# A change to a kernel

A Trainium2 kernel in Tile. Each change is traced through the code before it is run; then its result is given, and at the end why.

## The inputs

From the reference program:

~~~python
D_MODEL = 1024
BATCH = 1
SEQ = 256
DEPTH = 2
DIFF_QK_DIM = 64
DIFF_V_DIM = 2 * DIFF_QK_DIM
N_DIFF_HEADS = (D_MODEL // 2) // DIFF_V_DIM
DIFF_WIDTH = N_DIFF_HEADS * DIFF_V_DIM
SG_GROUP_DIM = 128
N_SG_GROUPS = (D_MODEL // 2) // SG_GROUP_DIM
SG_WIDTH = N_SG_GROUPS * SG_GROUP_DIM
MIX_WIDTH = DIFF_WIDTH + SG_WIDTH
CHUNK = 128
QK_COLS = N_DIFF_HEADS * 2 * DIFF_QK_DIM
IN_COLS = 2 * QK_COLS + DIFF_WIDTH + 2 * SG_WIDTH
ROPE_THETA = 10000.0
Q_BLOCK = 128
N_EXPERT_GROUPS = 4
EXPERTS_PER_GROUP = 8
N_EXPERTS = N_EXPERT_GROUPS * EXPERTS_PER_GROUP
TOP_K_IN_GROUP = 2
D_EXPERT = 512
DEEPNORM_ALPHA = (2.0 * DEPTH) ** 0.25
DEEPNORM_BETA = (8.0 * DEPTH) ** -0.25
LN_EPS = 1e-5
ADA_SCALE = 0.1
kernel_name = "hymba_diffattn_sgmlp_hmoe_deepnorm"
~~~

The reference program's inputs, by name, type and shape:

~~~text
x: float32 [1, 256, 1024]
c: float32 [1, 1024]
w_ada: float32 [2, 1024, 6144]
b_ada: float32 [2, 6144]
w_in: float32 [2, 1024, 2560]
lambda_q1: float32 [2, 64]
lambda_k1: float32 [2, 64]
lambda_q2: float32 [2, 64]
lambda_k2: float32 [2, 64]
subln_g: float32 [2, 128]
sg_ln_g: float32 [2, 4, 128]
sg_ln_b: float32 [2, 4, 128]
w_spatial: float32 [2, 4, 128, 128]
b_spatial: float32 [2, 4, 128]
w_out: float32 [2, 1024, 1024]
ln1_g: float32 [2, 1024]
ln1_b: float32 [2, 1024]
w_group: float32 [2, 1024, 4]
b_group: float32 [2, 4]
w_router: float32 [2, 4, 1024, 8]
b_router: float32 [2, 4, 8]
w_gate: float32 [2, 32, 1024, 512]
w_up: float32 [2, 32, 1024, 512]
w_down: float32 [2, 32, 512, 1024]
ln2_g: float32 [2, 1024]
ln2_b: float32 [2, 1024]
~~~

## The kernel

This version passes the check below. Parts that the changes do not touch are left out, as marked.

~~~python
import math
from contextlib import ExitStack
import concourse.bass as bass
import concourse.tile as tile
from concourse import mybir
from concourse._compat import with_exitstack
F32 = mybir.dt.float32
BF16 = mybir.dt.bfloat16
I32 = mybir.dt.int32
AF = mybir.ActivationFunctionType
ALU = mybir.AluOpType
AX = mybir.AxisListType
PSUM = bass.MemoryType.PSUM
P = 128
# ... lines 15 to 29 left out
):
    nc = tc.nc
    V, S, G, T = nc.vector, nc.scalar, nc.gpsimd, nc.tensor
    L = w_in.shape[0]
    D = x.shape[2]
    NT = x.shape[1]
    NTC = NT // P
    KD = D // P
    DE = w_gate.shape[3]
    KF = DE // P
    NE = w_gate.shape[1]
    NG = w_group.shape[2]
# ... lines 42 to 53 left out
    const = ctx.enter_context(tc.tile_pool(name="const", bufs=1))
# ... lines 55 to 59 left out
        def tile(shape, dt, tag, name):
            return small_pool.tile(shape, dt, tag=tag, name=name, bufs=2 if tag in TWO else 1)
    rows = ctx.enter_context(tc.tile_pool(name="rows", bufs=1))
    pa = ctx.enter_context(tc.tile_pool(name="pa", bufs=2, space=PSUM))
    py = ctx.enter_context(tc.tile_pool(name="py", bufs=4, space=PSUM))
    pm = ctx.enter_context(tc.tile_pool(name="pm", bufs=2, space=PSUM))
# ... lines 66 to 72 left out
    ADA_COLS = {"s1": (0, 2048), "g1": (2048, 3072), "s2": (3072, 5120), "g2": (5120, 6144)}
    def add_ada(l, part, ks):
        c0, c1 = ADA_COLS[part]
        n = 2048 // (c1 - c0)
        for k in ks:
            add(("ada", l, part, k), w_ada[l].rearrange("(p k) f -> p k f", k=KD)[:, n * k:n * k + n, c0:c1])
    def add_in(l, secs, halves=(0, 1)):
        for s in secs:
            w = w_in[l][:, s * 512:(s + 1) * 512]
            w = w.rearrange("(p k) f -> p k f", k=KD) if l else w.rearrange("(k p) f -> p k f", k=KD)
            for hf in halves:
                add(("in", l, s, hf), w[:, 4 * hf:4 * hf + 4, :])
# ... lines 85 to 102 left out
    def add_experts(l):
# ... lines 104 to 110 left out
        for i, unit in enumerate(UNITS):
            for nm, w in (("gate", w_gate), ("up", w_up)):
                for part in in_parts(i):
                    for place, _, _ in unit:
                        add((nm, l, place, part), of(w, place, KD, part))
            for part in down_parts(i):
                for place, _, _ in unit:
                    add(("down", l, place, part), of(w_down, place, KF, *part))
    Q_, K_, V_, U_, VS_ = 0, 1, 2, 3, 4
    for l in range(L):
        if l == 0:
            for hf in (0, 1):
                add_first(hf)
# ... lines 124 to 131 stand in the diff
            add_ada(l + 1, "s1", range(4))
        add_in(l, [V_])
# ... lines 134 to 142 stand in the diff
    slots = [both[i // 2][:, i % 2 * 2048:i % 2 * 2048 + 2048] for i in range(RING)]
    free = list(range(RING))
    last = []
    def choose(whole):
        pairs = [i for i in free if i ^ 1 in free]
# ... lines 148 to 154 left out
    pos = {"issued": 0, "done": 0}
    later = []
    def pump(limit=RING):
        while pos["issued"] < len(stream) and pos["issued"] - pos["done"] < limit:
            key, src = stream[pos["issued"]]
# ... lines 160 to 178 left out
            v = both[got[0] // 2] if whole else slots[got[0]]
            if len(src.shape) == 4:
                v = v.rearrange("p (k s f) -> p k s f", s=src.shape[2], f=src.shape[3])
            else:
                v = v.rearrange("p (k f) -> p k f", f=src.shape[2])[:, 0:src.shape[1], :]
            for d, s_ in [(v[:, j], src[:, j]) for j in range(2)] if len(src.shape) == 4 else [(v, src)]:
# ... lines 185 to 193 stand in the diff
            free.extend(slot_of.pop(key))
            pos["done"] += 1
        pump()
    class Work:
        def __init__(self, name, sizes):
            self.stack, self.sizes, self.name = ExitStack(), sizes, name
            self.pool = self.stack.enter_context(tc.tile_pool(name=name, bufs=1))
        def tile(self, shape, dt, tag, name, bufs=None):
            return self.pool.tile(shape, dt, tag=tag, name=f"{name}_{self.name}", bufs=bufs or self.sizes.get(tag, 1))
# ... lines 203 to 208 left out
    X = const.tile([P, NTC, KD, P], F32, name="X")
    fp = front_pool(0)
    xin = fp.tile([P, NTC, D], F32, tag="hT", name="xin")
    def Xn(tci, half=None):
        v = X[:, tci] if half is None else X[:, tci, :, half * 64:(half + 1) * 64]
        return v.rearrange("t k p -> t p k")
    badac = const.tile([P, L, 6, KD], F32, name="badac")
    cos = const.tile([P, NTC, 32], F32, name="cos")
    sin = const.tile([P, NTC, 32], F32, name="sin")
    bad0 = fp.tile([2 * KD, P], F32, tag="zv", name="bad0")
    nc.sync.dma_start(bad0, b_ada[0, 0:2 * D].rearrange("(r p) -> r p", p=P))
# ... lines 220 to 226 stand in the diff
                    compare_op=ALU.not_equal, fill=1.0)
    identb = const.tile([P, P], BF16, name="identb")
    V.tensor_copy(identb, ident)
    minus = const.tile([P, P], BF16, name="minus")
    V.tensor_scalar_mul(minus, ident, -1.0)
# ... lines 232 to 248 left out
    def dma(dst, src):
        later.append((dst, src))
    lncol = const.tile([P, 4, L, KD], F32, name="lncol")
    assert L == 2
# ... lines 253 to 256 left out
    V.tensor_tensor(pick, ident[:, 0:32], ident[:, 64:96], op=ALU.add)
    V.tensor_tensor(pick3, pick, ident[:, 96:128], op=ALU.add)
    rws = const.tile([NROW, 1], F32, name="rws")
    G.memset(rws, ALPHA)
    for r in (R_LN2G + L - 1, R_LN2B + L - 1):
# ... lines 262 to 265 left out
    sublnc = const.tile([P, L], F32, name="sublnc")
    selg = const.tile([P, 2], F32, name="selg")
    selh = const.tile([P, 2], F32, name="selh")
    for i in range(2):
        V.tensor_tensor(selh[:, i:i + 1], ident[:, 32 * i:32 * i + 1], ident[:, 64 + 32 * i:65 + 32 * i], op=ALU.add)
    for i in range(2):
        V.tensor_tensor(selg[:, i:i + 1], ident[:, 64 * i:64 * i + 1], ident[:, 64 * i + 32:64 * i + 33], op=ALU.add)
    wrs = [const.tile([P, KD, NG + NE], F32, name=f"wr{l}") for l in range(L)]
    lam = const.tile([P, L], F32, name="lam")
# ... lines 275 to 277 left out
    def load_spatial(l, fp):
        wsp = fp.tile([P, 4, P], F32, tag="wT", name=f"wsp{l}")
        if l == 0:
            dma(wsp, w_spatial[l].rearrange("g t s -> t g s"))
# ... lines 282 to 284 left out
    def spatial_T(l, fp):
        wsp = stage.pop(("w", l))
        G.affine_select(wsp, wsp, pattern=[[0, 4], [-1, P]], base=0, channel_multiplier=1,
                        compare_op=ALU.is_ge, fill=0.0)
        ps = pm.tile([P, 4, P], F32, tag="m", name=f"wTps{l}")
        for g in range(4):
            T.transpose(ps[:, g, :], wsp[:, g, :], ident)
        S.copy(wsp, ps)
# ... lines 293 to 298 stand in the diff
        V.memset(rw, 0.0)
        dma(rw[R_LN1G:R_LN1G + L], ln1_g)
        dma(rw[R_LN1B:R_LN1B + L], ln1_b)
        dma(rw[R_LN2G:R_LN2G + L], ln2_g)
        dma(rw[R_LN2B:R_LN2B + L], ln2_b)
        dma(rw[R_ADA:R_ADA + 2 * L], b_ada.rearrange("l (h s d) -> (l h) s d", h=2, s=3)[:, 2, :])
        dma(rw[R_SG:R_SG + L, 0:512], sg_ln_g.rearrange("l g f -> l (g f)"))
        dma(rw[R_SG:R_SG + L, 512:1024], sg_ln_b.rearrange("l g f -> l (g f)"))
        dma(rw[R_BS:R_BS + 1], b_spatial.rearrange("(o l) g t -> o (l g t)", o=1))
        dma(sublnc, subln_g.rearrange("l (p o) -> p l o", o=1))
        rb = rw[R_RT:R_RT + 1, 0:L * (NG + NE)].rearrange("o (l n) -> o l n", l=L)
        dma(rb[:, :, 0:NG], b_group.rearrange("(o l) g -> o l g", o=1))
        dma(rb[:, :, NG:], b_router.rearrange("(o l) g e -> o l (g e)", o=1))
        gst = fp.tile([1, 2, 2, L * 64], F32, tag="gr", name="lamst")
        lst = [gst[:, i] for i in range(2)]
        for i, w in enumerate((lambda_q1, lambda_k1, lambda_q2, lambda_k2)):
            dma(lst[i // 2][:, i % 2, :], w.rearrange("(o l) f -> o (l f)", o=1))
        stage["lam"] = lst
        load_spatial(0, fp)
        for i, w in enumerate((ln1_g, ln1_b, ln2_g, ln2_b)):
            dma(lncol[:, i], w.rearrange("l (p k) -> p l k", k=KD))
        copies = []
        def reorder(l, rg, rr):
            G.tensor_copy(wrs[l][:, :, 0:NG], rg)
            G.tensor_copy(wrs[l][:, :, NG:].rearrange("p k (g e) -> p g k e", g=NG), rr)
        for l in range(L):
            st = fp.tile([P, 3 * P], F32, tag="aT", name=f"rst{l}")
            rg = st[:, 0:KD * NG].rearrange("p (k g) -> p k g", g=NG)
            dma(rg, w_group[l].rearrange("(p k) g -> p k g", k=KD))
            rr = st[:, P:P + KD * NE].rearrange("p (g k e) -> p g k e", g=NG, e=EG)
            dma(rr, w_router[l].rearrange("g (p k) e -> p g k e", k=KD))
            copies.append(lambda l=l, rg=rg, rr=rr: reorder(l, rg, rr))
        return copies
    def setup_compute():
        lst = stage.pop("lam")
        sm = const.tile([1, 2, L], F32, name="lamsm")
        for i in range(2):
            V.tensor_tensor(lst[i][:, 0, :], lst[i][:, 0, :], lst[i][:, 1, :], op=ALU.mult)
            V.tensor_reduce(sm[:, i, :], lst[i][:, 0, :].rearrange("o (l f) -> o l f", l=L), axis=AX.X, op=ALU.add)
        ex = const.tile([1, 2, L], F32, name="lamex")
        S.activation(ex, sm, AF.Exp)
        lr = const.tile([1, L], F32, name="lamrow")
        V.tensor_tensor(lr, ex[:, 1, :], ex[:, 0, :], op=ALU.subtract)
        for l in range(L):
            V.tensor_scalar_add(lr[:, l:l + 1], lr[:, l:l + 1], -lam_init(l))
        stage["lr"] = lr
    def setup_lambda():
        lr = stage.pop("lr")
        ps = pm.tile([P, 512], F32, tag="m", name="lamps")
        T.matmul(ps[:, 0:L], onec[0:1, :].to_broadcast([1, P]), lr, start=True, stop=True)
        V.tensor_copy(lam, ps[:, 0:L])
    def scale_rows(fp):
# ... lines 351 to 353 left out
        V.tensor_copy(four, ident[0:NROW, 0:32].unsqueeze(1).to_broadcast([NROW, 4, 32]))
# ... lines 355 to 374 left out
    S.preload_act_table_set(LNEXP)
    modc = const.tile([P, L, 4, KD], F32, name="modc")
    def ada_add(l, first, raw):
        src = 0 if first == 0 else 3
        V.tensor_tensor(modc[:, l, first:first + 2, :], raw, badac[:, l, src:src + 2, :], op=ALU.add)
    def ada_sum(l, part, folded, meanwhile=None):
        ps = pa.tile([P, 512], F32, tag="a", name=f"ada{l}_{part}")
        if folded:
            for j in range(4):
                T.matmul(ps[32 * j:32 * j + 32], onec.to_broadcast([P, 32]),
                         held["ada", l, part, 0][:, 0, j * 512:(j + 1) * 512], start=True, stop=folded == KD)
            done(("ada", l, part, 0))
        for k in range(folded, KD):
            for j in range(4):
                T.matmul(ps[32 * j:32 * j + 32], cs(k), held["ada", l, part, k][:, 0, j * 512:(j + 1) * 512],
                         start=(k == 0), stop=(k == KD - 1))
            done(("ada", l, part, k))
            if meanwhile:
                meanwhile(k)
        return ps
    def first_sum(cc, meanwhile=None):
        ps = pm.tile([P, 512], F32, tag="m", name=f"first{cc}")
# ... lines 397 to 406 left out
    def first_cols(cc, ps, pool, meanwhile=None):
        r = pool.tile([P, 512], F32, tag="t2", name=f"firstr{cc}")
        S.copy(r, ps)
        if meanwhile:
            meanwhile()
        tp = pm.tile([P, 512], F32, tag="m", name="firstT")[:, 0:8].rearrange("p (k s) -> p k s", s=2)
# ... lines 413 to 417 left out
    def ada_cols(l, first, ps, pool, tps=None):
        r = pool.tile([P, 512], F32, tag="t2", name=f"adar{l}_{first}")
        S.copy(r, ps)
        raw = small.tile([P, 2, KD], F32, tag="adaraw", name=f"adaraw{l}_{first}")
        for k0 in (0, 4):
            tp = (tps or pm).tile([64, 4, 2, 2, 32], F32, tag="s" if tps else "m", name="adaT")
            for k in range(4):
                T.transpose(tp[:, k].rearrange("p w h c -> p (w h c)"), r[:, k0 + k::KD], ident)
            for h in range(2):
                V.tensor_copy(raw[64 * h:64 * h + 64, :, k0:k0 + 4].rearrange("p w k -> p k w"),
                              tp[:, :, :, h, 0])
# ... lines 429 to 435 stand in the diff
                if k == 0:
                    yield V.tensor_scalar_mul(acc[:, c], w[:, c], csl[:, k:k + 1])
                else:
                    yield V.scalar_tensor_tensor(acc[:, c], w[:, c], csl[:, k:k + 1], acc[:, c],
                                                 op0=ALU.mult, op1=ALU.add)
            if k:
                done(("ada", l, part, k))
    def gate_sum(l, part, which, ps=None):
        if ps is None:
            ps = pa.tile([P, 512], F32, tag="a", name=f"gate{l}_{part}")
            for i in range(2):
                spread(ps[64 * i:64 * i + 32], R_ADA + 2 * l + which // 3, i * 512, 512, True, False)
            ks = range(0, KD // 2, 2)
        else:
            ks = range(KD // 2, KD, 2)
        for k in ks:
            w = held["ada", l, part, k // 2]
            for i in range(2):
                for j in range(2):
                    p0 = 64 * i + 32 * j
                    T.matmul(ps[p0:p0 + 32], cs(k + j), w[:, j, i * 512:(i + 1) * 512],
                             start=(k == 0 and j == 1), stop=(k == KD - 2))
            done(("ada", l, part, k // 2))
        return ps
    def gate_copy(l, which, ps, pool, tag="t2"):
        r = pool.tile([P, 512], F32, tag=tag, name=f"gr{l}_{which}")
        S.copy(r, ps)
        return r
    def gate_finish(full, r):
        for h in range(2):
            ps2 = pm.tile([P, 512], F32, tag="m", name="gtps")
            T.matmul(ps2, selg[:, h:h + 1].to_broadcast([P, P]), r, start=True, stop=True)
            S.activation(full[:, h * 512:(h + 1) * 512], ps2, AF.Identity, bias=onec)
    def rescale_step(h, r, op):
        ps = pm.tile([P, 512], F32, tag="m", name="rsps")
        spread(ps, r, h * 512, 512, True, True)
        for tci in range(NTC):
# ... lines 473 to 477 left out
    def affine_cols(l, sub):
        gc = small.tile([P, KD], F32, tag=f"gc{sub}", name=f"gc{l}_{sub}")
        bc = small.tile([P, KD], F32, tag=f"bc{sub}", name=f"bc{l}_{sub}")
        sh, sc = modc[:, l, 2 * sub, :], modc[:, l, 2 * sub + 1, :]
        V.tensor_scalar_add(gc, sc, 1.0)
        g, b = (lncol[:, 0, l], lncol[:, 1, l]) if sub else (lncol[:, 2, l - 1], lncol[:, 3, l - 1])
        V.tensor_tensor(bc, b, gc, op=ALU.mult)
        V.tensor_tensor(bc, bc, sh, op=ALU.add)
        V.tensor_tensor(gc, gc, g, op=ALU.mult)
        return gc, bc
    def rstd_of(dst, v, scale, shape, nm, meanwhile=None):
        ve = small.tile(shape, F32, tag="rs_v" + nm, name="rsv")
        V.tensor_scalar(ve, v, scale, EPS, op0=ALU.mult, op1=ALU.add)
        y = small.tile(shape, F32, tag="rs_y" + nm, name="rsy")
        S.activation(y, ve, AF.Ln)
        S.activation(y, y, AF.Exp, scale=-0.5)
# ... lines 494 to 505 left out
        V.tensor_tensor(dst, y, t, op=ALU.mult)
# ... lines 507 to 512 left out
    def normalise(tci):
        st = small.tile([P, 2, 6], F32, tag="bnst", name="bnst")
        flat = X[:, tci].rearrange("t k p -> t (k p)")
        for h in range(2):
            V.bn_stats(st[:, h, :], flat[:, h * 512:(h + 1) * 512])
        mu, rs = mean_rstd(st)
        V.tensor_scalar(flat, flat, mu, rs, op0=ALU.subtract, op1=ALU.mult)
    def normalise_psum(tci, ps, st):
        mu, rs = mean_rstd(st)
        nm = small.tile([P, 1], F32, tag="nm", name="nm")
        V.scalar_tensor_tensor(nm, mu, -1.0, rs, op0=ALU.mult, op1=ALU.mult)
        S.activation(Xn(tci, 1), ps[1].rearrange("t (p k) -> t p k", k=KD), AF.Identity, scale=rs, bias=nm)
        V.tensor_scalar(Xn(tci, 0), ps[0].rearrange("t (p k) -> t p k", k=KD), mu, rs,
                        op0=ALU.subtract, op1=ALU.mult)
    def transpose_X(pool, tag, tci, kk):
        ps = pool.tile([P, 4, P], F32, tag=tag, name="hTps")
        for k in range(4):
            T.transpose(ps[:, k, :], X[:, tci, kk + k, :], ident)
        return ps
    def make_hT(dst_k, gc, bc, tci, early=None, both=True):
        for kk in range(0, KD, 4):
            ps = early.pop((tci, kk)) if early else transpose_X(pm, "m", tci, kk)
            for i in range(4):
                k = kk + i
                dst = dst_k(k)[:, tci * P:(tci + 1) * P]
                if kk == 0 and both:
                    V.tensor_scalar(dst, ps[:, i, :], gc[:, k:k + 1], bc[:, k:k + 1], op0=ALU.mult, op1=ALU.add)
                else:
                    S.activation(dst, ps[:, i, :], AF.Identity, scale=gc[:, k:k + 1], bias=bc[:, k:k + 1])
    def mixing(l, fp, y_prev, sts):
        hT = fp.tile([P, KD, NT], F32, tag="hT", name="hT")
        def section(l, s, tci):
            ps = pa.tile([P, 512], F32, tag="a", name=f"sec{l}_{s}_{tci}")
            for k in range(KD):
                T.matmul(ps, hT[:, k, tci * P:(tci + 1) * P], held["in", l, s, k // 4][:, k % 4, :],
# ... lines 548 to 551 left out
        def half_section(s, tci, hf, ps):
            for k in range(4 * hf, 4 * hf + 4):
                T.matmul(ps, hT[:, k, tci * P:(tci + 1) * P], held["in", 0, s, hf][:, k % 4, :],
# ... lines 555 to 557 left out
        def half_hT(hf):
            for tci in range(NTC):
                ps = early.pop((tci, 4 * hf))
                for i in range(4):
                    k = 4 * hf + i
                    dst, sh, sc = hT[:, k, tci * P:(tci + 1) * P], modc[:, 0, 0, k:k + 1], modc[:, 0, 1, k:k + 1]
                    if i % 2:
                        S.activation(dst, ps[:, i, :], AF.Identity, scale=sc, bias=sh)
                    else:
                        V.tensor_scalar(dst, ps[:, i, :], sc, sh, op0=ALU.mult, op1=ALU.add)
        if l > 0:
            gc, bc = affine.pop(l)
# ... lines 570 to 580 stand in the diff
                     for s, pool, tag in ((Q_, pa, "a"), (K_, py, "s")) for tci in range(NTC)]
            (_, _, q0), (_, _, q1), (_, _, k0), (_, _, k1) = tiles
            for s, tci, ps in tiles[:3]:
                half_section(s, tci, 0, ps)
            fsum = first_sum(1)
            def rest_of_k1():
                half_section(K_, 1, 0, k1)
            first_cols(1, fsum, fp, rest_of_k1)
            half_hT(1)
            half_section(Q_, 0, 1, q0)
            for tci in range(NTC):
                G.tensor_scalar_mul(X[:, tci], X[:, tci], ALPHA)
        qk = fp.tile([P, 2, H, NT], F32, tag="qk", name="qk")
        rq = {}
        def rope(ps, which, tci):
# ... lines 596 to 604 left out
            V.tensor_tensor(a[:, :, 0, :], a[:, :, 0, :], b[:, :, 0, :], op=ALU.subtract)
            V.tensor_tensor(a[:, :, 1, :], a[:, :, 1, :], b[:, :, 1, :], op=ALU.add)
            rq[which, tci] = a.rearrange("t m h f -> t (m h f)")
        def qk_T(which, tci):
            a = rq.pop((which, tci))
            ps = pm.tile([P, H, P], F32, tag="m", name="qkTps")
            for h in range(H):
                T.transpose(ps[:, h, :], a[:, h * P:(h + 1) * P], ident)
            S.copy(qk[:, which, :, tci * P:(tci + 1) * P], ps)
        zv = fp.tile([P, NTC, 512], F32, tag="zv", name="zv")
        def vs_part(tci):
            ps = section(l, VS_, tci)
            S.activation(zv[:, tci, :], ps, AF.Gelu)
        def vs_stats():
            mv = small.tile([P, NTC, 4, 2], F32, tag="sgmv", name="sgmv")
            for tci in range(NTC):
                for g in range(4):
                    st = small.tile([P, 6], F32, tag="sgst", name="sgst")
                    V.bn_stats(st, zv[:, tci, g * P:(g + 1) * P])
                    V.bn_aggr(mv[:, tci, g, :], st)
# ... lines 625 to 628 left out
        def vs_norm(mv, rs):
            for tci in range(NTC):
                for g in range(4):
                    z = zv[:, tci, g * P:(g + 1) * P]
                    V.tensor_scalar(z, z, mv[:, tci, g, 0:1], rs[:, tci, g:g + 1], op0=ALU.subtract, op1=ALU.mult)
            for c0, op in ((0, ALU.mult), (512, ALU.add)):
                ps = pm.tile([P, 512], F32, tag="m", name="sgps")
# ... lines 636 to 640 left out
        def scores(h):
            s_ps = [py.tile([P, 512], F32, tag="s", name=f"s{h}_{m}") for m in range(2)]
            for qc in range(2):
# ... lines 644 to 647 left out
                for m in range(2):
                    T.matmul(s_ps[m][:, c1 - P:c1], identb, maskb, start=False, stop=True,
                             skip_group_check=True)
# ... lines 651 to 730 left out
        def fold_on(n):
            for _ in range(n):
                next(folds, None)
        if l == 0:
# ... lines 735 to 740 left out
            half_section(K_, 1, 1, k1)
            qk_T(0, 1)
            rope(k0, 1, 0)
        else:
            q1 = section(l, Q_, 1)
# ... lines 746 to 748 left out
            fold_on(6)
            k0 = section(l, K_, 0)
            qk_T(0, 1)
            rope(k0, 1, 0)
            fold_on(7)
            k1 = section(l, K_, 1)
        qk_T(1, 0)
        rope(k1, 1, 1)
        fold_on(8)
# ... lines 758 to 762 left out
        fold_on(8)
        S.preload_act_table_set(LNEXP)
        mv, rs = vs_stats()
        zu = fp.tile([P, 4, NT], F32, tag="zu", name="zu")
        folds_too = ada_fold(l + 1, "s1") if l + 1 < L else iter(())
# ... lines 768 to 780 left out
        fold_on(12)
# ... lines 782 to 784 left out
        S.preload_act_table_set(LNEXP)
# ... lines 786 to 789 left out
        scores(1)
        vv = fp.tile([P, NTC, 512], F32, tag="zv", name="vv")
        S.copy(vv[:, 0, :], section(l, V_, 0))
        a_T(0)
        scores(2)
# ... lines 795 to 800 stand in the diff
        gt1 = cg[:, 1, :]
        att(0)
        att(1)
        if l + 1 < L:
            gr1 = gate_copy(l, 2, gate_sum(l, "g1", 2, gate_sum(l, "g1", 2)), fp, "gr")
# ... lines 806 to 812 left out
        def wo(tci, h, hf):
            w = held["out", l, h, hf]
            if hf == 1:
                o_ps[tci].append(py.tile([P, 512], F32, tag="s", name=f"wo{tci}{h}"))
            for kk in range(4):
                T.matmul(o_ps[tci][h], (cat, zu)[hf][:, kk, tci * P:(tci + 1) * P], w[:, kk, :],
                         start=(hf == 1 and kk == 0), stop=(hf == 0 and kk == 3))
            if tci == NTC - 1:
                done(("out", l, h, hf))
# ... lines 822 to 848 stand in the diff
        xv = Xn(tci, h)
        V.tensor_tensor(xv, xv, t.rearrange("t (p k) -> t p k", k=KD), op=ALU.add)
    def one_hot_max(lg, shape, nm, res):
        red = shape[:-1] + [1]
        n = shape[-1]
# ... lines 854 to 860 left out
        yield V.tensor_reduce(m, lg, axis=AX.X, op=ALU.max)
        yield V.tensor_tensor(oh, lg, m.to_broadcast(shape), op=ALU.is_equal)
        yield V.tensor_tensor(oh, oh, d.to_broadcast(shape), op=ALU.mult)
        yield V.tensor_reduce(f, oh, axis=AX.X, op=ALU.max)
        yield V.tensor_tensor(oh, oh, f.to_broadcast(shape), op=ALU.is_equal)
    def routing(l, wr, fp):
        Xp = fp.tile([P, KD, 3 * NTC * P // 2], F32, tag="Xp", name="Xp")
        parts = Xp.bitcast(BF16).rearrange("t k (a c d) -> t a c k d", a=3, c=NTC)
        left = {}
        def part(a, tci):
            if a == 0:
                S.copy(parts[:, 0, tci], X[:, tci])
# ... lines 873 to 887 stand in the diff
        NL = NG + NE
        ps2 = pa.tile([P, 512], F32, tag="a", name="rt2")
        lgp = ps2[:, 0:NTC * NL].rearrange("p (c n) -> p c n", c=NTC)
        def logits(tci):
            spread(lgp[:, tci], R_RT, l * NL, NL, True, False)
            for k in range(KD):
                T.matmul(lgp[:, tci], hk(k)[:, tci * P:(tci + 1) * P], wr[:, k, :], start=False, stop=(k == KD - 1))
# ... lines 895 to 932 stand in the diff
        le2 = lgbig[:, :, NL:NL + NE].rearrange("p c (g e) -> p c g e", g=NG)
        rg, ra, rb = [], [], []
        both = lgbig[:, :, NL + NE:].rearrange("p c (g e) -> p c g e", g=NG)
        ge = small.tile(sh3, F32, tag="ge", name="ge")
        def experts_of_groups():
# ... lines 938 to 940 left out
            yield V.tensor_tensor(both, ra[1], rb[1], op=ALU.add)
        def group():
            yield from one_hot_max(gl, sh3, "g", rg)
            yield V.tensor_tensor(ge, gl, rg[0].to_broadcast(sh3), op=ALU.subtract)
        g1 = group()
        for _ in experts_of_groups():
            next(g1, None)
        goh = rg[1]
        S.activation(ge, ge, AF.Exp)
        mk = small.tile(sh4, BF16, tag="mk", name="mk")
        V.tensor_tensor(mk, both, goh.unsqueeze(3).to_broadcast(sh4), op=ALU.mult)
# ... lines 952 to 960 left out
        posm = small.tile([P, NTC, NE], F32, tag="posm", name="posm")
        V.scalar_tensor_tensor(posm, mkf, -OFF, pos_ps, op0=ALU.mult, op1=ALU.add)
        def rest(pool):
            dv = small.tile([P, NTC, NG], F32, tag="dv", name="dv")
            V.tensor_tensor(dv, rb[0].rearrange("p c g o -> p c (g o)"), ra[0].rearrange("p c g o -> p c (g o)"),
                            op=ALU.subtract)
            S.activation(dv, dv, AF.Exp)
            gp = small.tile([P, NTC, 1], F32, tag="gp", name="gp")
            V.tensor_reduce(gp, ge, axis=AX.X, op=ALU.add)
# ... lines 970 to 984 left out
        def places(comb, pc, pool, done_):
# ... lines 986 to 991 left out
            yield V.tensor_reduce(rr, one, axis=AX.X, op=ALU.add)
# ... lines 993 to 999 left out
            for i, (src, dst) in enumerate(((kr, key), (iota[:, FIXED:NE], rank))):
                V.tensor_tensor(prod[0:1], one[0:1], src[0:1].unsqueeze(1).to_broadcast([1, NR, NR]), op=ALU.mult)
                V.tensor_reduce(dst[0:1, FIXED:], prod[0:1], axis=AX.X, op=ALU.add)
                yield V.tensor_scalar_add(kt[:, i, :], dst[0:1, FIXED:], OFF)
            keys[l] = kt
            V.tensor_tensor(pc[:, 0:NTC + 1, :], pc[:, 0:NTC + 1, :],
                            more.unsqueeze(1).to_broadcast([P, NTC + 1, NE]), op=ALU.subtract)
# ... lines 1007 to 1009 left out
            V.tensor_reduce(cm, pc[:, NTC, :], axis=AX.X, op=ALU.max)
# ... lines 1011 to 1013 left out
            done_["over"] = ovc, ci
            for nm, src in (("pos", posm), ("comb", comb)):
                for tci in range(NTC):
                    yield V.tensor_tensor(prod, one, src[:, tci, FIXED:].unsqueeze(1).to_broadcast(sh), op=ALU.mult)
# ... lines 1018 to 1024 stand in the diff
        wu = mp.tile([P, KD, P], F32, tag="XT", name="ovu", bufs=3)
        wd = [mp.tile([P, 512], F32, tag=tag, name=f"ovd_{tag}", bufs=1) for tag in ("a", "aT")]
        aT = mp.tile([P, NT], F32, tag="sg", name="ova", bufs=1)
        t = mp.tile([P, 512], F32, tag="t2", name="ovt")
        gps, ups = [pa.tile([P, 512], F32, tag="a", name=f"ovp{i}") for i in range(2)]
        ps = pm.tile([P, 512], F32, tag="m", name="ovps")
        with tc.If(n > SLOTS):
            parts = Xp.bitcast(BF16).rearrange("t k (a c d) -> t a c k d", a=3, c=NTC)
            for k in range(KD):
                for tci in range(NTC):
                    for a in range(3):
                        T.matmul(ps[:, tci * P:(tci + 1) * P], parts[:, a, tci, k, :], identb,
                                 start=(a == 0), stop=(a == 2))
                S.activation(Xp[:, k, 0:NT], ps[:, 0:NT], AF.Identity, scale=gc[:, k:k + 1], bias=bc[:, k:k + 1])
            with tc.For_i(0, NE, 1) as e:
                for kk in range(KF):
                    f0 = kk * P
# ... lines 1042 to 1048 left out
                    for pp, w in ((gps, wg), (ups, wu)):
                        for k in range(KD):
                            T.matmul(pp[:, 0:NT], w[:, k, :], Xp[:, k, 0:NT], start=(k == 0), stop=(k == KD - 1))
                    S.activation(aT, gps[:, 0:NT], AF.Silu)
# ... lines 1053 to 1060 left out
    def last_rows(l, mp):
        fg = mp.tile([P, D], F32, tag="XT", name="fing", bufs=3)
        fb = mp.tile([P, D], F32, tag="Xp", name="finb")
        for row, r in ((fg, R_LN2G + l), (fb, R_LN2B + l)):
            for h in range(2):
                ps = pm.tile([P, 512], F32, tag="m", name="finps")
# ... lines 1067 to 1073 stand in the diff
            g = mp.tile([P, NTC, 2 * P], BF16, tag="G", name=f"G{q}")
            for u, unit in enumerate(UNITS[2 * q:2 * q + 2]):
                (p0, _, w), n = unit[0], len(unit)
                sh = [P, NTC, n, w]
                V.tensor_tensor(g[:, :, u * P:(u + 1) * P].rearrange("p c (e s) -> p c e s", s=w),
                                iota[:, 0:w].unsqueeze(1).unsqueeze(1).to_broadcast(sh),
                                posm[:, :, p0:p0 + n].unsqueeze(3).to_broadcast(sh), op=ALU.is_equal)
            Gs[q] = g
        def weights(q):
            t = mp.tile([P, NTC, 2 * P], F32, tag="W", name=f"W{q}")
# ... lines 1084 to 1091 left out
        def gather(q, js=(0, 1)):
            g = Gs[q]
            nj = len(js)
            for j in js:
                XTs[2 * q + j] = mp.tile([P, KD, P], F32, tag="XT", name=f"XT{2 * q + j}", bufs=3)
            for kk in range(0, KD, 2):
                ps = pm.tile([P, 2, 2, P], F32, tag="m", name="gps")[:, :, 0:nj, :]
                for k in (kk, kk + 1):
                    for a in range(3):
                        for tci in range(NTC):
                            T.matmul(ps[:, k - kk].rearrange("p j s -> p (j s)"), parts[:, a, tci, k, :],
                                     g[:, tci, js[0] * P:(js[-1] + 1) * P], start=(a == 0 and tci == 0), stop=(a == 2 and tci == NTC - 1))
                for k in (kk, kk + 1):
                    for i, j in enumerate(js):
                        dst = XTs[2 * q + j][:, k, :]
                        if kk % 4 == 0:
                            V.tensor_scalar(dst, ps[:, k - kk, i, :], gc[:, k:k + 1], bc[:, k:k + 1],
                                            op0=ALU.mult, op1=ALU.add)
                        else:
                            S.activation(dst, ps[:, k - kk, i, :], AF.Identity,
                                         scale=gc[:, k:k + 1], bias=bc[:, k:k + 1])
        y = [[py.tile([P, 512], F32, tag="s", name=f"y{tci}{h}") for h in range(2)] for tci in range(NTC)]
        wts, eos, fin = {}, {}, None
        st = small.tile([P, NTC, 2, 6], F32, tag="bnst2", name="bnst2")
        def proj(i, nm):
            xt = XTs[i]
            ps = pa.tile([P, 512], F32, tag="a", name=f"{nm}{i}")
            for k in range(KD):
                part = next(q for q in in_parts(i) if q[0] <= k < q[1])
                for place, c0, w in UNITS[i]:
                    T.matmul(ps[c0:c0 + w], xt[:, k, c0:c0 + w],
                             held[nm, l, place, part][:, k - part[0], :], start=(k == 0), stop=(k == KD - 1))
                if k == part[1] - 1:
                    done(*[(nm, l, place, part) for place, _, _ in UNITS[i]])
            return ps
        def scatter(i, tci, hs=(0, 1)):
            wt, eo = wts[i], eos[i]
            for h in hs:
                T.matmul(y[tci][h], wt[:, tci, :], eo[:, h, :],
                         start=(i == 0), stop=(i == NU - 1))
        def add_x():
            for tci in range(NTC):
                for h in range(2):
                    T.matmul(y[tci][h], ident, Xn(tci, h), start=False, stop=False)
        def w_T(i):
            w = Ws[i // 2]
            ps = pm.tile([P, NTC, P], F32, tag="m", name="wtps")
            for tci in range(NTC):
                T.transpose(ps[:, tci, :], w[:, tci, (i % 2) * P:(i % 2 + 1) * P], ident)
            t = mp.tile([P, NTC, P], F32, tag="wt", name=f"wt{i}", bufs=1)
            S.copy(t, ps)
# ... lines 1143 to 1151 stand in the diff
        placed = {}
        sort = places(comb, pc, mp, placed)
        def sort_on(until):
            while until not in placed and next(sort, None) is not None:
                pass
        sort_on("over")
        for i in range(NU):
            gps = proj(i, "gate")
            sg = mp.tile([P, 512], F32, tag="sg", name=f"sg{i}", bufs=1)
            S.activation(sg, gps, AF.Silu)
# ... lines 1162 to 1169 left out
            a = mp.tile([P, 512], F32, tag="a", name=f"act{i}", bufs=1)
            V.tensor_tensor(a, sg, ups, op=ALU.mult)
            if i == 0:
                gate_finish(gt2, gr)
                gather(0, (1,))
            if i % 2 == 0 and i // 2 + 1 < NQ:
                if i == 0:
                    sort_on("pos")
# ... lines 1178 to 1180 left out
            ps = pm.tile([P, KF, P], F32, tag="m", name="atps")
            for kk in range(KF):
                T.transpose(ps[:, kk, :], a[:, kk::KF], ident)
            aT = mp.tile([P, KF, P], F32, tag="aT", name=f"eaT{i}", bufs=1)
# ... lines 1185 to 1195 left out
            eo = mp.tile([P, 2, 512], F32, tag="eo", name=f"eo{i}", bufs=1)
            eos[i] = eo
            dps = [pm.tile([P, 512], F32, tag="m", name="dps") for h in range(2)]
            for part in down_parts(i):
                ks, cs_ = part
                for kk in range(*ks):
                    for h in range(cs_[0] // 512, cs_[1] // 512):
                        c0 = h * 512 - cs_[0]
                        for place, s0, w in UNITS[i]:
                            T.matmul(dps[h][s0:s0 + w], aT[:, kk, s0:s0 + w],
                                     held["down", l, place, part][:, kk - ks[0], c0:c0 + 512],
                                     start=(kk == 0), stop=(kk == KF - 1))
                done(*[("down", l, place, part) for place, _, _ in UNITS[i]])
# ... lines 1209 to 1211 left out
                if last and part == ((0, 2), (512, 1024)):
                    for tci in range(NTC):
                        scatter(i, tci, (0,))
                    for tci in range(NTC):
                        V.bn_stats(st[:, tci, 0, :], y[tci][0])
            if i == NU - 3:
                rescale(R_LN1G + l, R_LN1B + l)
            if i == NU - 2:
                spill(l, gc, bc, Xp, *placed["over"], gt2, mp)
                add_x()
                if l + 1 == L:
                    fin = last_rows(l, mp)
                if l + 1 < L:
                    affine[l + 1] = affine_cols(l + 1, 0)
# ... lines 1226 to 1232 stand in the diff
    early, affine = {}, {}
    for l in range(L):
# ... lines 1235 to 1242 stand in the diff
            bad0T = const.tile([P, 2, KD], F32, name="bad0T")
            def first_X(m):
                if m == 1:
                    ps = pm.tile([P, 512], F32, tag="m", name="badT")
                    T.transpose(ps[:, 0:2 * KD], bad0, ident[0:2 * KD, 0:2 * KD])
                    V.tensor_copy(bad0T.rearrange("p s k -> p (s k)"), ps[:, 0:2 * KD])
                    x_in()
                elif m == 2:
                    for kk in (0, 4):
                        for tci in range(NTC):
                            ps = py.tile([P, 4, P], F32, tag="s", name="hTps")
                            for k in range(4):
# ... lines 1255 to 1260 stand in the diff
            load_spatial(l, fp)
# ... lines 1262 to 1269 stand in the diff
            for tci in range(NTC):
                V.bn_aggr(mv[:, tci, :], sts[tci])
            rs = small.tile([P, NTC], F32, tag="frs", name="frs")
            os = [mp.tile([P, D], F32, tag="XT", name=f"o{tci}", bufs=3) for tci in range(NTC)]
            pieces = [(tci, h, slice(h * 512, (h + 1) * 512)) for tci in range(NTC) for h in range(2)]
            def centre():
                for tci, h, cs in pieces:
                    yield V.scalar_tensor_tensor(os[tci][:, cs], y[tci][h], mv[:, tci, 0:1], fg[:, cs],
                                                 op0=ALU.subtract, op1=ALU.mult)
            centred = centre()
            rstd_of(rs, mv[:, :, 1], 1.0, [P, NTC], "fin", centred)
            for _ in centred:
                pass
            for tci, h, cs in pieces:
                o = os[tci][:, cs]
                V.scalar_tensor_tensor(o, o, rs[:, tci:tci + 1], fb[:, cs], op0=ALU.mult, op1=ALU.add)
                (nc.sync if h else S).dma_start(out[0, tci * P:(tci + 1) * P, cs], o)
        mp.stack.close()
_INS = ['x', 'c', 'w_ada', 'b_ada', 'w_in', 'lambda_q1', 'lambda_k1', 'lambda_q2', 'lambda_k2', 'subln_g',
# ... lines 1289 to 1320 left out
~~~

## The check

Each version is built for the chip and then run in the instruction-level simulator with its race detector on. The run must end, and the outputs must be finite and agree with the reference within bounds. A version can fail by a data race, a semaphore race, a deadlock, NaN or inf, wrong values, a read of memory that it has not written, or a refusal by the build. The simulator fills memory that was never written with NaN and refuses most reads of bytes that still belong to an earlier tile. Tile gives a tile its slot at its first write; tiles of one tag take their slots in the order in which the code first writes them, while other ready work may be reordered; a deadlock over slots is found when the kernel is built.

## Change 1, to the kernel above

~~~diff
--- before.py
+++ after.py
@@ -124,8 +124,10 @@
                 add_in(l, [Q_, K_], (hf,))
             add_in(l, [VS_])
         if l > 0:
-            add_ada(l, "g1", range(4))
-            add_in(l, [Q_, K_, VS_])
+            add_ada(l, "g1", range(2))
+            add_in(l, [Q_])
+            add_ada(l, "g1", range(2, 4))
+            add_in(l, [K_, VS_])
         add_ada(l, "s2", range(4 if l == 0 else 8))
         add_in(l, [U_])
         if l + 1 < L:
@@ -134,9 +136,8 @@
         if l + 1 < L:
             add_ada(l, "g1", range(4))
             add_ada(l + 1, "s1", range(4, 8))
+            add_ada(l, "s2", range(4, 8))
         add_out(l)
-        if l == 0:
-            add_ada(l, "s2", range(4, 8))
         add_ada(l, "g2", range(4))
         add_experts(l)
     both = [ring.tile([P, 8 * 512], F32, tag=f"w{i}", name=f"w{i}") for i in range(RING // 2)]
@@ -185,9 +186,10 @@
                 nc.sync.dma_start(d, s_, **cond)
             held[key] = v
             pos["issued"] += 1
-            for d, s_ in later[:3]:
-                nc.sync.dma_start(d, s_)
-            del later[:3]
+            if pos["issued"] >= 12:
+                for d, s_ in later[:3]:
+                    nc.sync.dma_start(d, s_)
+                del later[:3]
     def done(*keys):
         for key in keys:
             held.pop(key)
@@ -220,7 +222,6 @@
     pump(4)
     for tci in range(NTC):
         nc.sync.dma_start(xin[:, tci, :], x[0, tci * P:(tci + 1) * P, :])
-    nc.sync.dma_start(badac, b_ada.rearrange("l (s p k) -> p l s k", s=6, k=KD))
     ident = const.tile([P, P], F32, name="ident")
     G.memset(ident, 0.0)
     G.affine_select(ident, ident, pattern=[[-1, P]], base=0, channel_multiplier=1,
@@ -293,6 +294,7 @@
         return wsp
     def setup_loads(fp):
         dma(cos, rope_cos.rearrange("(c p) f -> p c f", p=P))
+        dma(badac, b_ada.rearrange("l (s p k) -> p l s k", s=6, k=KD))
         dma(sin, rope_sin.rearrange("(c p) f -> p c f", p=P))
         rw = fp.tile([NROW, D], F32, tag="zu", name="rw")
         stage["rw"] = rw
@@ -429,7 +431,7 @@
         ada_add(l, first, raw)
     def ada_fold(l, part):
         acc = held["ada", l, part, 0][:, 0, :]
-        for k in range(4 if (l, part) == (0, "s2") else KD):
+        for k in range(KD):
             w = held["ada", l, part, k][:, 0, :]
             for j in range(4):
                 c = slice(j * 512, (j + 1) * 512)
@@ -570,11 +572,12 @@
             gsum1 = gate_sum(l, "g1", 2)
             normalise_psum(0, y_prev[0], sts[0])
             make_hT(lambda k: hT[:, k], gc, bc, 0, early)
-            gate_sum(l, "g1", 2, gsum1)
+            V.bn_stats(sts[1][:, 1, :], y_prev[1][1])
             normalise_psum(1, y_prev[1], sts[1])
             q0 = section(l, Q_, 0)
+            make_hT(lambda k: hT[:, k], gc, bc, 1, early)
+            gate_sum(l, "g1", 2, gsum1)
             gr1 = gate_copy(l, 2, gsum1, fp, "gr")
-            make_hT(lambda k: hT[:, k], gc, bc, 1, early)
         else:
             half_hT(0)
             tiles = [(s, tci, pool.tile([P, 512], F32, tag=tag, name=f"sec0_{s}_{tci}"))
@@ -795,6 +798,8 @@
         a_T(1)
         scores(3)
         S.copy(vv[:, 1, :], section(l, V_, 1))
+        if l == 0:
+            fold_on(6)
         ovs = [py.tile([P, 512], F32, tag="s", name=f"att{qc}").rearrange("t (h d) -> t h d", h=H) for qc in range(NTC)]
         cg = fp.tile([P, 2, D], F32, tag="hT", name="cg")
         cat = cg[:, 0, :].rearrange("p (h t) -> p h t", h=H)
@@ -822,27 +827,30 @@
         ats = [att_norm(ovs[tci], tci) for tci in range(NTC)]
         ovs.clear()
         fold_too(6)
-        asum2 = None
         for tci in range(NTC):
             for h in range(2):
                 wo(tci, h, 1)
-            if l > 0 and tci == 0:
-                asum2 = ada_sum(l, "s2", KD)
-            elif l > 0:
-                ada_cols(l, 2, asum2, fp)
             att_T(tci, ats[tci])
             fold_too(8 if tci == 0 else 0)
+            fold_on(0 if tci == 0 else 6)
         ats.clear()
-        asum = None
+        asum = asum2 = None
         for tci in range(NTC):
             for h in range(2):
                 if tci == 0 and h == 0 and l + 1 < L:
                     asum = ada_sum(l + 1, "s1", 8)
                 elif tci == 0 and h == 1 and l + 1 < L:
                     ada_cols(l + 1, 0, asum, fp)
+                elif tci == 1 and h == 0:
+                    asum2 = ada_sum(l, "s2", KD)
+                elif tci == 1 and h == 1:
+                    ada_cols(l, 2, asum2, fp)
                 wo(tci, h, 0)
                 residual(tci, h, o_ps[tci][h], gt1, fp)
-            normalise(tci)
+                if tci == 0 and h == 0:
+                    fold_on(4)
+            if tci == 0:
+                normalise(0)
     def residual(tci, h, ps, gt, pool):
         t = pool.tile([P, 512], F32, tag="t2", name="res")
         V.tensor_tensor(t, ps, gt[:, h * 512:(h + 1) * 512], op=ALU.mult)
@@ -873,15 +881,15 @@
                 return
             for h in range(2):
                 k = slice(4 * h, 4 * h + 4)
-                S.copy(parts[:, a, tci, k], left[tci][h].rearrange("t (k d) -> t k d", k=4))
-        def subtract(a, tci):
-            if a == 0:
-                left[tci] = [py.tile([P, 512], F32, tag="s", name=f"left{tci}{h}") for h in range(2)]
-            for h in range(2):
+                S.copy(parts[:, a, tci, k], left[tci, h].rearrange("t (k d) -> t k d", k=4))
+        def subtract(a, tci, hs=(0, 1)):
+            for h in hs:
                 k = slice(4 * h, 4 * h + 4)
                 if a == 0:
-                    T.matmul(left[tci][h], ident, X[:, tci, k, :], start=True, stop=False)
-                T.matmul(left[tci][h], minus, parts[:, a, tci, k], start=False, stop=True, skip_group_check=(a > 0))
+                    pool, tag = ((py, "s"), (pm, "m"))[tci]
+                    left[tci, h] = pool.tile([P, 512], F32, tag=tag, name=f"left{tci}{h}")
+                    T.matmul(left[tci, h], ident, X[:, tci, k, :], start=True, stop=False)
+                T.matmul(left[tci, h], minus, parts[:, a, tci, k], start=False, stop=True, skip_group_check=(a > 0))
         hTs = [fp.tile([P, KD // 2, NT], F32, tag="XT", name=f"hT{i}") for i in range(2)]
         def hk(k):
             return hTs[k // 4][:, k % 4]
@@ -895,38 +903,29 @@
         for kk in (0, 4):
             early[0, kk] = transpose_X(pm, "m", 0, kk)
         part(0, 0)
-        if l == 0:
-            asum2 = ada_sum(l, "s2", KD // 2)
-            ada_cols(l, 2, asum2, fp, py)
-            gc, bc = affine_cols(l, 1)
-            subtract(0, 0)
-            make_hT(hk, gc, bc, 0, early)
-            part(1, 0)
-        else:
-            gc, bc = affine_cols(l, 1)
-            make_hT(hk, gc, bc, 0, early, both=False)
-            subtract(0, 0)
-            gsum = gate_sum(l, "g2", 5)
-            part(1, 0)
+        gc, bc = affine_cols(l, 1)
+        make_hT(hk, gc, bc, 0, early, both=False)
+        gsum = gate_sum(l, "g2", 5)
+        subtract(0, 0)
+        normalise(1)
         for kk in (0, 4):
-            early[1, kk] = transpose_X(pm, "m", 1, kk)
+            early[1, kk] = transpose_X(py, "s", 1, kk)
         make_hT(hk, gc, bc, 1, early)
         part(0, 1)
+        part(1, 0)
         logits(0)
-        subtract(1, 0)
         logits(1)
         lgbig = fp.tile([P, NTC, NL + 2 * NE], F32, tag="wt", name="lgbig")
         lg = lgbig[:, :, 0:NL]
         V.tensor_copy(lg, lgp)
         subtract(0, 1)
+        subtract(1, 0)
+        part(1, 1)
         part(2, 0)
-        part(1, 1)
-        if l == 0:
-            gsum = gate_sum(l, "g2", 5)
-        else:
-            gate_sum(l, "g2", 5, gsum)
+        gate_sum(l, "g2", 5, gsum)
         subtract(1, 1)
         part(2, 1)
+        gr = gate_copy(l, 5, gsum, fp)
         gl = lg[:, :, 0:NG]
         sh3, sh4 = [P, NTC, NG], [P, NTC, NG, EG]
         le = lg[:, :, NG:].rearrange("p c (g e) -> p c g e", g=NG)
@@ -1018,7 +1017,7 @@
                     yield V.tensor_reduce(src[:, tci, FIXED:], prod, axis=AX.X, op=ALU.add)
                 done_[nm] = True
         hTs.clear()
-        return gc, bc, Xp, posm, rest, places, gsum
+        return gc, bc, Xp, posm, rest, places, gr
     def spill(l, gc, bc, Xp, ovc, ci, gt, mp):
         n = nc.values_load(ci[0:1, 0:1], min_val=0, max_val=NT + 32)
         wg = Xp[:, :, NT:NT + P]
@@ -1067,7 +1066,7 @@
                 spread(ps, r, h * 512, 512, True, True)
                 (V.tensor_copy if h else S.copy)(row[:, h * 512:(h + 1) * 512], ps)
         return fg, fb
-    def experts(l, gc, bc, Xp, posm, rest, places, gsum, mp):
+    def experts(l, gc, bc, Xp, posm, rest, places, gr, mp):
         Gs, Ws, XTs = {}, {}, {}
         parts = Xp.bitcast(BF16).rearrange("t k (a c d) -> t a c k d", a=3, c=NTC)
         def selection(q):
@@ -1143,9 +1142,6 @@
             wts[i] = t
         selection(0)
         gather(0, (0,))
-        if l == 0:
-            gate_sum(l, "g2", 5, gsum)
-        gr = gate_copy(l, 5, gsum, mp)
         comb, pc = rest(mp)
         gt2 = rows.tile([P, D], F32, tag="row", name=f"gt{l}")
         weights(0)
@@ -1226,7 +1222,8 @@
         S.preload_act_table_set(LNEXP)
         for tci in range(NTC):
             scatter(NU - 1, tci, (1,))
-            V.bn_stats(st[:, tci, 1, :], y[tci][1])
+            if tci == 0 or l + 1 == L:
+                V.bn_stats(st[:, tci, 1, :], y[tci][1])
         sts = [st[:, tci] for tci in range(NTC)]
         return y, sts, fin
     y, sts = None, None
@@ -1235,8 +1232,6 @@
         if l == 0:
             copies = setup_loads(fp)
             pump()
-            for f in copies:
-                f()
             def x_in():
                 for tci in range(NTC):
                     (V.tensor_copy if tci else S.copy)(X[:, tci], xin[:, tci].rearrange("t (p k) -> t k p", k=KD))
@@ -1255,6 +1250,9 @@
                                 T.transpose(ps[:, k, :], xin[:, tci, (kk + k) * P:(kk + k + 1) * P], ident)
                             early[tci, kk] = ps
             first_cols(0, first_sum(0, first_X), fp)
+            assert not later
+            for f in copies:
+                f()
             del xin
         else:
             fp = front_pool(l)
@@ -1262,8 +1260,8 @@
         mixing(l, fp, y, sts)
         fp.stack.close()
         mp = moe_pool(l)
-        gc, bc, Xp, posm, rest, places, gsum = routing(l, wrs[l], mp)
-        y, sts, fin = experts(l, gc, bc, Xp, posm, rest, places, gsum, mp)
+        gc, bc, Xp, posm, rest, places, gr = routing(l, wrs[l], mp)
+        y, sts, fin = experts(l, gc, bc, Xp, posm, rest, places, gr, mp)
         if l + 1 == L:
             fg, fb = fin
             mv = small.tile([P, NTC, 2], F32, tag="fmv", name="fmv")
~~~

### Trace

1. The hunks in order.
- Stream: layer 1 becomes g1 0-1, Q, g1 2-3, K, VS. Layer 0's s2 4-7 move ahead of `out`.
- `later` copies start only once `pos["issued"] >= 12`.
- The `badac` load moves into `later`.
- `ada_fold` always runs KD=8 parts.
- Layer 1: `gate_sum`'s second half moves behind `section(l, Q_, 0)`, and one `bn_stats` moves into `mixing`.
- Mixing: extra `fold_on` calls. `ada_sum(l, "s2", KD)` and its `ada_cols` move to tci 1 of the hf 0 pass. `normalise(1)` leaves mixing.
- Routing: `left` is keyed (tci, h), and tci 1 uses pm "m". Early transposes of tci 1 use py "s". `gr` is copied here.
- Experts: receives `gr`; the last `bn_stats` of y[1] is skipped when l is 0. `copies` run after `first_cols`, behind `assert not later`.

2. Does the consumption order match the layer 1 stream? The first `gate_sum` has ks 0,2 and releases g1 0 and 1. Q section 0 then reads `held["in",1,0,*]`. The second call has ks 4,6 and reads g1 2 and 3, which come directly behind Q's two halves. The new stream has that same order, so no key is wanted before those in front of it have been issued within a small window.

3. Is `later` empty at the assert? Printed `dma` calls: cos, badac, sin (3); ln rows (4); R_ADA (1); R_SG (2); R_BS (1); subln (1); router bias (2); lambdas (4); w_spatial (1); lncol (4); router weights (4). The sum is 27, which needs nine issues from the twelfth on, so `issued` = 20. RING is in a left-out line. With RING = 16, `pump()` reaches 16 and copies 15; four releases in `first_sum(0)` reach 20 and empty the list exactly. RING and those releases are not printed, so the assert cannot be closed fully. The count lands exactly on a natural value, which speaks for a measured choice.

4. Who reads these bytes before the copies are traced? `first_X` uses `bad0`, `xin` and `ident`. `bad0T` comes from `bad0`, loaded directly. `badac` is read in `ada_add`, whose calls from `ada_cols` come later in mixing. `reorder` reads rg and rr only after the assert. Each write precedes its read in the printed program, so Tile orders them.

5. Does the eight-part fold in layer 0 find its keys? Printed calls before the scores are `fold_on(8)`, `fold_on(8)`, `fold_on(12)`, a total of 28 yields. The 17th `next` performs `done(s2,3)` and then reads `held["ada",0,"s2",4]`. Keys ahead of it and possibly still held: s2 0 (1), s1 0-3 (4), V (2), g1 (4), s1 4-7 (4), which is 15 if U has been released. With 16 slots s2 4 is then the sixteenth and is issued. Each further `done` pumps one more, so s2 5 and 6 follow. U's release is in left-out lines; if `folds_too` has released s1 parts the margin grows. A missing key would raise an error in the build, so this is the tightest place.

6. Is the fold finished before `ada_sum(l, "s2", KD)`? The 33rd `next` finishes the generator and performs `done(s2,7)`. Layer 0 makes 28 + 6 + 6 + 4 = 44 calls; layer 1 makes 6+7+8+8+12 = 41 plus 6. In both cases the accumulator in slot s2 0 is complete. `folded` = 8 makes the remaining loop empty, and `start=True, stop=True` is set for each 32-row block, each in its own quadrant. The fold closes correctly.

7. PSUM during the second output pass: `o_ps` holds four py tiles. `asum` and `asum2` are pa tiles, each copied by `ada_cols` before the next need. `adaT` and the rescale tiles are in pm. In the layer 1 front part pa holds `gsum1` and q0; `gate_copy` releases `gsum1` before `q1` is written. Nothing there waits on a later tile.

8. PSUM in routing. pm: early[0,0] and early[0,4] take both, and `make_hT` for tci 0 empties them. pa: rt2 and `gsum`, two of two. py: left(0,0), left(0,1), then early[1,0], early[1,4], four of four. The `o_ps` tiles before them were read in `residual`. early[1] is emptied by `make_hT(…, 1, early)`. `subtract(0, 1)` puts left(1,0) and left(1,1) in pm, both free, and no printed pm tile is written before `part(2, 1)`. Then y's four py tiles follow part(2,0). No cycle appears.

9. Are the split values right? For tci 0: subtract 0, part 1, subtract 1, part 2. For tci 1: subtract(0,1), part(1,1), subtract(1,1), part(2,1). Each copy follows its subtraction. The a=1 matmul uses `start=False`; the Trainium skill's PSUM page says it adds where the bits are set, and the a=0 group set them. Each left tile has its own bank, so no other first matmul clears it.

10. Is X ready? `normalise(1)` stands before `transpose_X(py, "s", 1, kk)` and `part(0, 1)`, after both residuals. `subtract(0, 0)` reads X[:,0], normalised in mixing.

11. `bn_stats(sts[1][:, 1, :], y_prev[1][1])` stands before `normalise_psum(1, …)`, where `mean_rstd` reads it. Its other half was written in experts. For the last layer `l + 1 == L` keeps both. The statistics are all written.

12. `gr` is now a t2 tile of the same mp pool, read at i == 0 by `gate_finish`. Unless a left-out routing line writes t2, its slot is not wanted earlier. Both g2 halves are summed before the copy: keys 0,1, then 2,3. `gate_copy` is a ScalarE read of PSUM, which is legal.

13. The counts in steps 6, 8, 9 and 11 close. The riskiest new access is `held["ada",0,"s2",4]`, closed by `done` calling `pump()` if the ring has slots enough; the assert on `later` leans on the ring's size too. Both would fail in the build. The forecast is a pass, with that reserve.

Verdict before the run: it passes the check (chance of passing: 73 in 100).

### Result

The version passed the check. It also gave the right result on a Trainium2 chip.

## Why change 1 passed

A near version read memory that it had not written, or went out of bounds:

~~~text
RuntimeError: Attempt to read data for sbuf tensor rst0_front0_169 (id: 47) accessed memory that's uninitialized
~~~

From that version to this one:

~~~diff
--- before.py
+++ after.py
@@ -1233,6 +1233,4 @@
             copies = setup_loads(fp)
             pump()
-            for f in copies:
-                f()
             def x_in():
                 for tci in range(NTC):
@@ -1253,4 +1251,7 @@
                             early[tci, kk] = ps
             first_cols(0, first_sum(0, first_X), fp)
+            assert not later
+            for f in copies:
+                f()
             del xin
         else:
~~~

The riskiest place is the order between the deferred loads and their readers. The change drains `later` three entries at a time, and only once `pos["issued"] >= 12`. `reorder` reads `rg` and `rr`, views of the `rst` tiles whose four loads are the last of 27 printed `dma` entries.

The near version ran `for f in copies: f()` directly after `pump()`. If RING is 16 (its line is not printed), that `pump()` passes issues 12 to 16 and emits 15 entries, so no `rst` load has been traced. Tile orders accesses in the order in which the code makes them, so the `G.tensor_copy` has no earlier writer to wait for. The message names exactly that tile: `rst0_front0_169`, "uninitialized".

This version calls the copies after `first_cols(0, first_sum(0, first_X), fp)`, behind `assert not later`. The assert makes the build stop unless every deferred load has been emitted. In the kernel before the change, draining began with no threshold: 12 issues of three cover all the entries on the same reading of RING. The deciding rule, that a load must be traced before its reader, comes from the code and the message.

The trace in hindsight. The forecast was right. Steps 3 and 4 decided it: 27 entries need nine issues, 12 to 20, and "`reorder` reads rg and rr only after the assert". Step 13 ranks `held["ada",0,"s2",4]` as riskiest; the near version's run shows the `rst` reads as a real fault on this path.

Step 6 undercounts: "41 plus 6" omits the `fold_on(4)` at `tci == 0 and h == 0`, which runs in both layers, so the printed layer 1 calls total 51. Both 47 and 51 exceed the 33 needed.

Steps 3 and 5 rest on a guessed RING of 16, and step 3 also on unprinted releases. Step 12 leaves open a hidden `t2` write. The pass settles that the assert held, that the s2 keys were present and that no slot deadlock arose. It does not confirm the value of RING.

To carry over. When loads go through a deferred queue and its draining is delayed, count the entries already emitted at each reader's place in the program, and check that every reader of a queued tile stands behind the point where that tile's loads have been emitted.
